# A change to a kernel

A Trainium2 kernel in raw Bass. Each change is traced through the code before it is run; then its result is given, and at the end why.

## The inputs

From the reference program:

~~~python
D_MODEL = 1024
BATCH = 1
SEQ = 512
DEPTH = 2
GRID_W = 64
CTX_LEN = 256
HEAD_DIM = 128
A_Q_HEADS = 4
A_KV_HEADS = 2
B_Q_HEADS = 4
B_KV_HEADS = 2
A_GROUP = A_Q_HEADS // A_KV_HEADS
B_GROUP = B_Q_HEADS // B_KV_HEADS
A_QW = A_Q_HEADS * HEAD_DIM
A_KVW = A_KV_HEADS * HEAD_DIM
B_QW = B_Q_HEADS * HEAD_DIM
B_KVW = B_KV_HEADS * HEAD_DIM
ATTN_SECTIONS = (A_QW, A_KVW, A_KVW, B_QW, B_KVW, B_KVW)
ATTN_IN = A_QW + 2 * A_KVW + B_QW + 2 * B_KVW
ATTN_MIX = A_QW + B_QW
ATTN_SCALE = HEAD_DIM ** -0.5
Q_BLOCK = 128
WINDOW = 128
ROPE_THETA = 10000.0
ROPE_AXIS_DIM = HEAD_DIM // 2
GLA_HEADS = 4
GLA_KEY_DIM = D_MODEL // 2
GLA_VAL_DIM = D_MODEL
GLA_DK = GLA_KEY_DIM // GLA_HEADS
GLA_DV = GLA_VAL_DIM // GLA_HEADS
GLA_IN = 2 * GLA_KEY_DIM + 2 * GLA_VAL_DIM
GLA_GATE_RANK = 16
GLA_GATE_NORM = 16.0
GLA_CHUNK = 64
D_FF = 2816
CONV_W = 3
N_ATTN_LAYERS = (DEPTH + 1) // 2
N_GLA_LAYERS = DEPTH // 2
DEEPNORM_ALPHA = (2 * DEPTH) ** 0.25
EPS = 1e-6
def setup_inputs(seed: int = 0) -> dict:
    key = jax.random.key(seed)
    ks = jax.random.split(key, 23)
    def nrm(k, shape, scale):
        return jax.random.normal(k, shape, jnp.float32) * scale
    d, f = D_MODEL, D_FF
    na, ng = N_ATTN_LAYERS, N_GLA_LAYERS
    return {
        'x': nrm(ks[0], (BATCH, SEQ, d), 1.0),
        'c': nrm(ks[1], (BATCH, d), 1.0),
        'ctx': nrm(ks[2], (BATCH, CTX_LEN, d), 1.0),
        'c_ctx': nrm(ks[3], (d,), 1.0),
        'ada_w': nrm(ks[4], (DEPTH, d, 6 * d), 0.5 * d ** -0.5),
        'ada_b': nrm(ks[5], (DEPTH, 6 * d), 0.01),
        'ln_g': 1.0 + nrm(ks[6], (DEPTH, 2, d), 0.02),
        'ln_b': nrm(ks[7], (DEPTH, 2, d), 0.02),
        'ffn_w_up': nrm(ks[8], (DEPTH, d, 2 * f), d ** -0.5),
        'ffn_conv_w': nrm(ks[9], (DEPTH, CONV_W, 2 * f), CONV_W ** -0.5),
        'ffn_conv_b': nrm(ks[10], (DEPTH, 2 * f), 0.01),
        'ffn_w_down': nrm(ks[11], (DEPTH, f, d), DEEPNORM_BETA * f ** -0.5),
        'attn_w_in': nrm(ks[12], (na, d, ATTN_IN), d ** -0.5),
        'attn_q_norm': 1.0 + nrm(ks[13], (na, HEAD_DIM), 0.02),
        'attn_k_norm': 1.0 + nrm(ks[14], (na, HEAD_DIM), 0.02),
        'attn_sink': nrm(ks[15], (na, B_Q_HEADS), 0.5),
        'attn_w_out': nrm(ks[16], (na, ATTN_MIX, d), DEEPNORM_BETA * ATTN_MIX ** -0.5),
        'gla_w_in': nrm(ks[17], (ng, d, GLA_IN), d ** -0.5),
        'gla_w_a1': nrm(ks[18], (ng, 2, d, GLA_GATE_RANK), d ** -0.5),
        'gla_w_a2': nrm(ks[19], (ng, 2, GLA_GATE_RANK, GLA_KEY_DIM), GLA_GATE_RANK ** -0.5),
        'gla_b_a': 1.0 + nrm(ks[20], (ng, 2, GLA_KEY_DIM), 0.5),
        'gla_head_norm': 1.0 + nrm(ks[21], (ng, GLA_DV), 0.02),
        'gla_w_out': nrm(ks[22], (ng, GLA_VAL_DIM, d), DEEPNORM_BETA * GLA_VAL_DIM ** -0.5),
    }
def setup_inputs(seed=0):
    import zlib
    import numpy as np
    out = dict(_drawn_inputs(seed))
    spreads = {}
    factors = {'ctx': 4.134,
     'c_ctx': 3.07,
     'ada_b': 8.0,
     'ffn_conv_b': 25.443,
     'attn_q_norm': 8.0,
     'attn_k_norm': 8.0,
     'attn_sink': 64.0,
     'gla_w_a1': 3.751,
     'gla_w_a2': 3.864,
     'gla_b_a': 3.005,
     'gla_head_norm': 46.752}
    for name, (base, spread) in spreads.items():
        noise = np.random.default_rng([zlib.crc32(name.encode()), seed]).standard_normal(out[name].shape)
        drawn = base * np.exp(spread * noise) if base else spread * noise
        out[name] = jnp.asarray(drawn.astype(out[name].dtype))
    for name, factor in factors.items():
        out[name] = (out[name] * factor).astype(out[name].dtype)
    return out
~~~

## The kernel

This version passes the check below. Parts that the changes do not touch are left out, as marked.

~~~python
from contextlib import ExitStack, nullcontext
import concourse.bass as bass
from concourse import mybir
FP32 = mybir.dt.float32
FP32R = mybir.dt.float32r
ALU = mybir.AluOpType
ACT = mybir.ActivationFunctionType
AX = mybir.AxisListType
P = 128
D_MODEL = 1024
KT = D_MODEL // P
LAT = 512
CTX = 256
TOK = LAT + CTX
# ... lines 15 to 18 left out
N_KV = 2
D_FF = 2816
FT = D_FF // P
FF_GROUPS = (8, 8, 6)
# ... lines 23 to 28 stand in the diff
ALPHA = 4 ** 0.25
EPS = 1e-6
ROPE_THETA = 10000.0
MASKED = -1e30
# ... lines 33 to 38 left out
N_FFN = 2 * FT + KT * len(FF_GROUPS)
S_GLA = S_FFN0 + N_FFN
S_GLA_Q = S_GLA + 1 + GLA_HEADS
# ... lines 42 to 62 left out
class Order:
    def __init__(self, engine, sem):
        self.engine, self.sem, self.n, self.extra = engine, sem, 0, 0
    def mark(self, instruction):
        instruction.then_inc(self.sem, 1)
        self.n += 1
        return self.n + self.extra
    def wait(self, value=None):
        self.engine.wait_ge(self.sem, self.n + self.extra if value is None else value)
# ... lines 72 to 76 left out
def trunk(nc, x_in, vec_in, rep_in, slabs_in, gates_in, first_in, ada_in, rope_in, band_in, eye_in, a2_in, level_in, out):
    ctx = ExitStack()
    with ctx:
        top = [(nc.sbuf_base + 31) // 32 * 32]
        def place(name, shape, dtype=FP32, at=None):
# ... lines 82 to 100 left out
        ada_at = top[0]
# ... lines 102 to 107 left out
        cond_rep_at = top[0]
# ... lines 109 to 122 left out
        def scratch(at, *shapes, dtype=FP32):
            got = []
            for name, shape in shapes:
                size = 4
                for n in shape:
                    size *= n
                got.append(nc.alloc_sbuf_tensor_at(name, [P, *shape], dtype, offset=at))
                at += (size + 31) // 32 * 32
            assert at <= nc.sbuf_usable_end, (shapes, at, nc.sbuf_usable_end)
            return got, at
        [qkv], _ = scratch(hid_at, ("qkv", [S_ATTN_V, TOK]))
        [rope, square_a, rope_c, rope_s, junk_a, band], _ = scratch(
            free_at, ("rope", [2, LAT]), ("square_a", [3, TOK]), ("rope_c", [2, LAT]), ("rope_s", [2, LAT]),
            ("junk_a", [KT * P]), ("band", [3 * P]))
        [v_tok, row, head_r, probs, probs_t], _ = scratch(
            free_at, ("v_tok", [TOK // P, 4 * P]), ("row", [8, 8]), ("head_r", [6, TOK // P]), ("probs", [2, TOK]),
            ("probs_t", [2, TOK]))
        [junk_o], _ = scratch(free_at + 4 * 4 * TOK, ("junk_o", [KT * P]))
        [sum1, sum2, tmp, acc_g, acc_v, hid_f, sq_t], _ = scratch(
            free_at, ("sum1", [TOK]), ("sum2", [TOK]), ("tmp", [2, TOK]), ("acc_g", [TOK]), ("acc_v", [TOK]),
            ("hid_f", [TOK]), ("sq_t", [2, TOK]))
# ... lines 144 to 154 stand in the diff
        assert q_in_end <= cond_rep_at + 8 * KT * P
        [o_buf, fold1, fold2], _ = scratch(gla_at, ("o_buf", [2, LAT]), ("fold1", [2, LAT // 2]), ("fold2", [2, LAT // 4]))
        fold0 = nc.alloc_sbuf_tensor_at("fold0", [P, 2, LAT], FP32, offset=raw_at + 3 * 4 * KT * P)
        k_tok = nc.alloc_sbuf_tensor_at("k_tok", [P, 5, P], FP32, offset=raw_at)
# ... lines 159 to 162 left out
        [level_f], _ = scratch(gla_at, ("level_f", [GLA_LEVELS, P]))
        [chunk_sum, decay], _ = scratch(sums_at, ("chunk_sum", [2, GLA_HEADS, 6]), ("decay", [2, GLA_HEADS, 6]))
        [o_hi2], at = scratch(x_at, ("o_hi2", [KT, LAT]), dtype=FP32R)
        [pairs, o_g], at = scratch(at, ("pairs", [2, LAT]), ("o_g", [2, LAT]))
        assert at <= x_at + 4 * KT * TOK
        [faded], at = scratch(x_at + 4 * KT * TOK, ("faded", [4, LAT]))
        [o_lo2], at = scratch(at, ("o_lo2", [KT, LAT]), dtype=FP32R)
        assert at <= hid_at
        [key_sides], _ = scratch(at - 2 * 4 * LAT, ("key_sides", [2, LAT]))
        x_sum = [nc.alloc_sbuf_tensor_at(f"x_sum{k}", [P, LAT], FP32, offset=w_at + 4 * KT * P * (1, 3, 0, 2)[k // 2]
                                         + 4 * LAT * (k % 2)) for k in range(KT)]
        pm = [ctx.enter_context(nc.psum_tensor(f"pm{j}", [P, 1024], FP32)) for j in range(4)]
        names = ["split_hi", "split_lo", "slab_done", "psum_free", "ada_done", "ada_taken", "rep_in", "rep_done", "rep_spread",
                 "vec_in", "const_in", "cond_done", "ones_done", "x_ready",
                 "hid_ready", "act_seq", "dve_seq", "pool_seq", "out_done", "ssq_done", "squared", "normed",
# ... lines 178 to 184 stand in the diff
                 "o_std", "o_rms", "o_scaled", "o_gated", "o_hi_done", "o_ready", "exp_sink",
                 "var_done", "std2", "less_mean", "mean_done", "rms_done", "spread", "r_done", "squared_h",
                 "x_sum", "gate_done", "gate_copied", "gate_open", "added", "sink_done", "low_v", "low_p", "ln_scaled", "stat_a", "mean_b", "stat_copied", "key_r"]
        sem = {n: ctx.enter_context(nc.semaphore(n)) for n in names}
# ... lines 189 to 206 left out
        def col(name, k=0, n=1):
            return vec[:, bass.ds(VEC[name] + k, n)]
# ... lines 209 to 218 left out
        def bank_of(src, tokens=TOK):
            return src[:, 0:LAT] if tokens == LAT else src.rearrange("p (a b) -> p a b", b=512)[:, :, 0:HALF]
        def tile_for(v, tokens=TOK):
            return v if tokens == LAT else v.rearrange("p (a b) -> p a b", b=HALF)
# ... lines 223 to 225 left out
        STATE = ((3, 0, 1, 2, 3), (0, 3, 2, 1, 0))
# ... lines 227 to 241 left out
        GATE_STEPS = {}
# ... lines 243 to 269 left out
        def growing(b, slots, right):
            m = 1 << b
            first, apart = slots
# ... lines 273 to 289 left out
        def _(sp):
            sp.dma_start(vec[:, :], vec_in).then_inc(sem["vec_in"], 16)
            sp.dma_start(cond_rep[0:1, :, :], rep_in).then_inc(sem["rep_in"], 16)
            def slab_load(s, slot):
                if not (isinstance(s, int) and s < 4):
                    sp.wait_ge(sem["split_lo"], s - 3)
                sp.dma_start(raw[slot][:, :], slabs_in[s]).then_inc(raw_in[slot], 16)
            def ada_load(n, slot, taken=None):
                sp.wait_ge(sem["ada_taken"], n - 1 if taken is None else taken)
                sp.dma_start(ada_w[slot][:, :, :].rearrange("p a b -> p (a b)"), ada_in[n]).then_inc(ada_in_sem[slot], 16)
            for m in range(KT // 2):
                for j in (2 * m + 1, 2 * m):
                    sp.dma_start(ada_w[j][:, :, :].rearrange("p a b -> p (a b)"), (first_in[m] if j % 2 == 0 else ada_in[FIRST_PAIRS[j]])).then_inc(
                        ada_first[j], 16)
                    if j % 2 == 1:
                        sp.dma_start(h_res[:, 2 * m:2 * m + 2, :], x_in[:, 2 * m:2 * m + 2, :]).then_inc(x_loaded[m], 16)
# ... lines 306 to 310 left out
            sp.dma_start(rope[:, :, :], rope_in).then_inc(sem["const_in"], 16)
# ... lines 312 to 325 left out
            sp.dma_start(eye[:, :], eye_in).then_inc(sem["const_in"], 16)
            sp.dma_start(band[:, :], band_in).then_inc(sem["const_in"], 16)
# ... lines 328 to 352 left out
            with sp.Fori(2, 12) as i:
# ... lines 354 to 356 left out
                        ada_load(2 * i + u // 2 + 19, 1 - u // 2)
            for i in range(12, 17):
                for u in range(4):
                    slab_load(4 * i + u + S_FFN0, u)
# ... lines 361 to 367 stand in the diff
            slab_load(S_GLA_OUT - 1, 0)
            def gate_load(i):
                if i < 2:
                    sp.wait_ge(sem["split_lo"], S_GLA_OUT - 3 + i)
                else:
                    sp.wait_ge(sem["gate_done"], i - 1)
                sp.dma_start(gate_raw(i)[:, :], gates_in[i]).then_inc(gate_in[i % 2], 16)
            gate_load(0)
            gate_load(1)
            sp.wait_ge(sem["ld_done"], 2 * GLA_HEADS)
            sp.dma_start(level_f[:, :, :], level_in).then_inc(sem["level_in"], 16)
            for i in range(2, KT):
                gate_load(i)
            for u in range(2):
                sp.wait_ge(sem["gate_done"], KT - 1 + u)
                slab_load(S_GLA_OUT + u, 1 + u)
            sp.wait_ge(sem["gram_done"], LEVELS * GLA_HEADS)
            slab_load(S_GLA_OUT + 2, 3)
            sp.wait_ge(sem["s_prod"], 2 * GLA_HEADS)
            sp.wait_ge(sem["q_done"], GLA_HEADS)
# ... lines 388 to 391 left out
            for n in range(KT):
                sp.wait_ge(sem["h_ready"], n + 1)
                sp.dma_start(out[:, n, :], h_res[:, n, 0:LAT]).then_inc(sem["out_done"], 16)
            sp.wait_ge(sem["out_done"], 16 * KT)
        @block.tensor
        def _(pe):
            def slab_high_first(base, u, hi, lo, tokens, tiles=KT, banks=2):
# ... lines 399 to 401 left out
                pe.wait_ge(sem["psum_free"], s + 1 - banks)
# ... lines 403 to 412 left out
            def slab(base, i, u, hi, lo, tokens, tiles=KT, ready=None, value=0, banks=2):
# ... lines 414 to 416 left out
                if not (isinstance(s, int) and s < 2):
                    pe.wait_ge(sem["psum_free"], s + 1 - banks)
# ... lines 419 to 428 left out
            def first_slabs(base, hi, lo, tokens, tiles, before=None):
                for n, (k, ready, value) in enumerate(tiles):
                    if before is not None:
                        before(n)
                    if n == 0:
                        pe.wait_ge(sem["split_lo"], base + 2)
                        if base > 0:
                            pe.wait_ge(sem["psum_free"], base)
# ... lines 437 to 448 left out
            def first_modulated(base, c, tokens):
# ... lines 450 to 452 left out
                pe.wait_ge(sem["psum_free"], base)
# ... lines 454 to 458 left out
                def low(slot, k):
# ... lines 460 to 535 left out
            for j in range(KT // 2):
                s = S_ATTN_V + j
                pe.wait_ge(sem["split_lo"], s + 1)
                for t in range(TOK // P):
                    if j == 0 and t == 2:
                        pe.wait_ge(sem["psum_free"], S_ATTN_V - 1)
                    if j == 0 and t == 4:
                        pe.wait_ge(sem["psum_free"], S_ATTN_V)
# ... lines 544 to 617 left out
            def first_down(s, tokens, tiles, hidden):
# ... lines 619 to 628 left out
                pe.wait_ge(sem["psum_free"], s - 3)
# ... lines 630 to 633 left out
                pe.wait_ge(sem["psum_free"], s - 2)
# ... lines 635 to 656 left out
                    s += KT
            ffn(S_FFN0, 0, TOK)
            stats(1)
            def logits(j):
# ... lines 661 to 673 stand in the diff
                if n == 1:
                    slab_high_first(S_GLA, n + 1, x_hi, x_lo, TOK)
                elif n > 1:
                    slab(S_GLA, 0, n + 1, x_hi, x_lo, TOK if n < GLA_HEADS else LAT)
# ... lines 678 to 680 left out
            def value_slab(g, j):
# ... lines 682 to 684 left out
                for t in range(TOK // P):
                    if (g, j, t) == (0, 0, 0):
                        pe.wait_ge(sem["psum_free"], S_GLA_Q)
                    if (g, j, t) == (0, 0, 2):
                        pe.wait_ge(sem["psum_free"], S_GLA_V - 1)
# ... lines 690 to 698 stand in the diff
                        k = 2 * j + kk
                        for x, w in ((x_hi, w_hi), (x_hi, w_lo), (x_lo, w_hi)):
                            last = pe.matmul(value_bank(g, t), x[:, k, t * P:(t + 1) * P], w[slot][:, 4 * P * kk:4 * P * (kk + 1)],
                                             start=(k == 0 and x is x_hi and w is w_hi), stop=(k == KT - 1 and x is x_lo))
# ... lines 703 to 766 left out
            def gate_tiles(step_):
                if step_ not in GATE_STEPS:
                    return
                i, first, end = GATE_STEPS[step_]
# ... lines 771 to 812 left out
        def _(act):
            order = Order(act, sem["act_seq"])
            def split(s, slot):
                act.wait_ge(raw_in[slot % 4], 16 * (s // 4 + 1) if isinstance(s, int) else s)
                act.activation(w_hi[slot % 2][:, :], raw[slot % 4][:, :], ACT.Copy).then_inc(sem["split_hi"], 1)
            def step(base, i, u, evacuate, first=False, ahead=True, out=None):
                s = base + u + 4 * i
                act.wait_ge(sem["slab_done"], s + 1)
                src = pm[(base + u) % 2 if out is None else out]
                if first:
                    evacuate(s, i, u, src)
                nxt = base + u + 2
                if ahead and not (isinstance(s, int) and s + 2 >= N_SLABS):
                    act.wait_ge(raw_in[nxt % 4], 16 * (nxt // 4 + 1) + 16 * i)
                    act.activation(w_hi[nxt % 2][:, :], raw[nxt % 4][:, :], ACT.Copy).then_inc(sem["split_hi"], 1)
                if not first:
                    evacuate(s, i, u, src)
            act.wait_ge(sem["vec_in"], 16)
            act.activation(cond[:, :, :].rearrange("p a b -> p (a b)"), col("cond", 0, 2 * KT), ACT.Silu).then_inc(
# ... lines 832 to 837 left out
            def modulate(n, c, tokens):
# ... lines 839 to 849 left out
                if n >= 1:
                    act.wait_ge(sem["mod_f"], KT * (c + 1) + n + 1)
                    act.activation(x_hi[:, n, 0:tokens], mod_t[:, n % 4, 0:tokens], ACT.Copy).then_inc(sem["x_hi_done"], 1)
            def high_part(n, first, tokens):
                act.wait_ge(sem["mod_f"], first + n + 1)
                act.activation(x_hi[:, n, 0:tokens], mod_t[:, n % 4, 0:tokens], ACT.Copy).then_inc(sem["x_hi_done"], 1)
# ... lines 856 to 865 left out
            def copy_qkv(s, i, u, src):
                act.activation(tile_for(qkv[:, bass.ds(s, 1), :].rearrange("p a b -> p (a b)")), bank_of(src), ACT.Copy).then_inc(sem["psum_free"], 1)
# ... lines 868 to 877 left out
            def copy_attn_value(t):
                act.activation(v_tok[:, t, :], attn_value_bank(t), ACT.Copy).then_inc(sem["v_copied"], 1)
# ... lines 880 to 886 left out
            act.sem_inc(sem["psum_free"], N_ATTN_IN - S_ATTN_V)
            def copy_turned(n):
                width = len(UNITS[n]["tiles"]) * P
                act.wait_ge(sem["turned"], n + 1)
                act.activation(probs_t[:, n % 2, 0:width], pm[n % 3][:, 0:width], ACT.Copy).then_inc(sem["turn_copied"], 1)
            def out_hi(n):
                u = UNITS[n]
                act.wait_ge(sem["pv_done"], n + 1)
                act.activation(x_hi[:, u["out"], u["q0"]:u["q0"] + P], weighed(n), ACT.Copy).then_inc(
                    sem["o_hi"], 1)
            def exponentiate(n):
# ... lines 898 to 905 left out
                if u["sink"] is not None:
                    act.activation(r[:, 3:4], col("sink", u["sink"]), ACT.Exp, bias=r[:, 1:2], scale=-1.0).then_inc(
# ... lines 908 to 920 left out
            def residual_phase(base, layer, part, tokens, norm=None, after=None):
# ... lines 922 to 924 left out
                def evacuate(s, i, u, src):
# ... lines 926 to 936 left out
                    last.then_inc(sem["psum_free"], 1)
# ... lines 938 to 953 left out
            def norm_phase(c, tokens):
                act.wait_ge(sem["var_done"], c + 1)
                n = tokens // P
                act.activation(small[:, 2, 0:n], small[:, 1, 0:n], ACT.Sqrt, bias=col("eps")).then_inc(sem["std2"], 1)
                if c == 3:
                    for n in range(KT):
                        act.wait_ge(sem["centred"], KT * c + n + 1)
                        act.activation(h_res[:, n, 0:tokens], h_res[:, n, 0:tokens], ACT.Identity, bias=col("ln_b", KT * c + n),
                                       scale=col("ln_g", KT * c + n)).then_inc(sem["h_ready"], 1)
# ... lines 963 to 968 left out
            def ffn(base, layer, tokens):
                s0 = base
                done = FT * layer
                for g, tiles in enumerate(FF_GROUPS):
                    for part in ([range(1), act.Fori(1, tiles // 2)] if g == 0 else [act.Fori(0, tiles // 2)]):
                      with nullcontext(0) if isinstance(part, range) else part as i:
                        for u in range(4):
                            def evacuate(s, i, u, src):
# ... lines 977 to 980 left out
                                act.wait_ge(sem["acc_free"], pair + 1)
# ... lines 982 to 985 left out
                                if u % 2 == 1:
                                    act.wait_ge(sem["psum_free"], s)
                                    act.activation(acc_g[:, 0:tokens], acc_g[:, 0:tokens], ACT.Silu).then_inc(
                                        sem["silu_done"], 1)
                                    act.wait_ge(sem["acc_free"], pair + 2)
                                    act.activation(hid_hi[:, bass.ds(2 * i + u // 2, 1), 0:tokens],
                                                   hid_f[:, 0:tokens].rearrange("p (a b) -> p a b", a=1), ACT.Copy).then_inc(sem["hid_split"], 1)
                            step(s0, i, u, evacuate, out=u)
                    done += tiles
                    s0 += 2 * tiles
                    residual_phase(s0, layer, G2, tokens, norm=None if g < 2 else 1 + 2 * layer,
                                   after=None if g else 2 * layer)
                    s0 += KT
# ... lines 999 to 1007 stand in the diff
                both_ways = (2 * h, 2 * h + 1)
                for j in both_ways:
                    act.wait_ge(sem["logit_done"], j + 1)
                    if j >= 2:
                        act.wait_ge(sem["ld_done"], j - 1)
                    act.activation(soft[:, j % 2, :], pm[2 + j % 2][:, 0:TOK], ACT.Abs, bias=col("b_a", j)).then_inc(
                        sem["abs_done"], 1)
                for j in both_ways:
                    act.wait_ge(sem["abs_done"], j + 1)
                    order.mark(act.activation(soft[:, j % 2, :], soft[:, j % 2, :], ACT.Exp, scale=-1.0))
                order.wait()
                for j in both_ways:
                    act.activation(soft[:, j % 2, :], soft[:, j % 2, :], ACT.Ln, bias=1.0).then_inc(sem["log_done"], 1)
            def take_query(s, i, u, src):
                act.activation(gla_q[:, u - 1 - GLA_HEADS, :], src[:, 0:LAT], ACT.Copy, scale=P ** -0.5).then_inc(sem["psum_free"], 1)
# ... lines 1023 to 1027 left out
            act.wait_ge(sem["ld_done"], 2 * GLA_HEADS)
# ... lines 1029 to 1033 left out
            act.activation(chunk_sum[:, :, :, :].rearrange("p a b c -> p (a b c)"),
                           chunk_sum[:, :, :, :].rearrange("p a b c -> p (a b c)"), ACT.Copy, scale=INV).then_inc(
# ... lines 1036 to 1040 left out
            def copy_value(g, t):
                act.activation(gla_v[:, t, 4 * P * g:4 * P * (g + 1)], value_bank(g, t), ACT.Copy).then_inc(sem["v_copied"], 1)
# ... lines 1043 to 1057 left out
            act.sem_inc(sem["psum_free"], 8)
# ... lines 1059 to 1069 left out
            def copy_keys(q):
# ... lines 1071 to 1076 left out
                act.activation(k_tok[:, 4, :], turned_key(4), ACT.Copy).then_inc(sem["k_copied"], 1)
            def set_keys(h):
# ... lines 1079 to 1082 left out
                act.activation(faded[:, 1:3, :], gla_k[:, h:h + 1, 0:LAT].to_broadcast([P, 2, LAT]), ACT.Copy).then_inc(
# ... lines 1084 to 1098 left out
            def keep_queries(h):
# ... lines 1100 to 1102 left out
                act.activation(*two_queries(True), ACT.Copy).then_inc(sem["q_kept"], 1)
            def diagonal(h):
# ... lines 1105 to 1112 left out
                act.activation(pairs[:, h % 2, :], level_bank(n), ACT.Copy, scale=2.0).then_inc(sem["level_used"], 1)
# ... lines 1114 to 1119 left out
            def output_std(h):
# ... lines 1121 to 1123 left out
                act.activation(head_std[:, :], head_bank, ACT.Sqrt, bias=col("eps"), scale=1.0 / (2 * P)).then_inc(
                    sem["o_std"], 1)
            def finish_head(h):
                for vt in range(2):
                    act.wait_ge(sem["o_scaled"], 2 * h + vt + 1)
                    act.activation(o_hi2[:, 2 * h + vt, :], o_buf[:, vt, :], ACT.Copy).then_inc(sem["o_hi_done"], 1)
            def copy_gate(step_):
                if step_ in GATE_READY:
                    i = GATE_READY[step_]
                    act.wait_ge(sem["gate_done"], i + 1)
                    act.activation(gla_g[:, i, :], gate_bank, ACT.Copy).then_inc(sem["gate_copied"], 1)
# ... lines 1135 to 1199 left out
        def _(dve):
# ... lines 1201 to 1205 left out
            def step(base, i, u, evacuate=None, first=False, ahead=True, out=None):
                s = base + u + 4 * i
                src = pm[(base + u) % 2 if out is None else out]
                if first:
                    evacuate(s, i, u, src)
                if ahead and not (isinstance(s, int) and s + 2 >= N_SLABS):
                    rest(s + 2, base + u + 2)
                if evacuate is not None and not first:
                    evacuate(s, i, u, src)
            dve.memset(mean_w[:, :], 1.0 / D_MODEL).then_inc(sem["ones_done"], 1)
            dve.memset(ones[:, :], 1.0).then_inc(sem["ones_done"], 1)
            dve.memset(acc_g[:, 0:1], 0.0).then_inc(sem["acc_free"], 1)
# ... lines 1218 to 1276 left out
                dve.wait_ge(sem["psum_free"], h + 1)
# ... lines 1278 to 1363 left out
            def residual_phase(base, tokens, scale, norm=None, beside=None, per=0, after=None):
                first = done[0]
# ... lines 1366 to 1368 left out
                def evacuate(s, i, u, src):
                    n = 4 * i + u
                    dve.wait_ge(sem["psum_free"], s + 1)
                    old = scale if after is None else scaled_ln[:, after, 0, bass.ds(n, 1)]
                    dve.scalar_tensor_tensor(tile_of(n, tokens), tile_of(n, tokens), old,
                                             tmp[:, u % 2 if not isinstance(n, int) else n % 2, 0:tokens],
                                             ALU.mult, ALU.add).then_inc(sem["residual"], 1)
                    if norm is not None and n < KT - 1:
                        dve.wait_ge(sem["residual"], first + n + 1)
                        if not (norm == 0 and n == 0):
                            dve.wait_ge(sem["added"], (KT - 1) * norm + n)
                        dve.tensor_tensor(sum1[:, 0:tokens], sum1[:, 0:tokens], tile_of(n, tokens), ALU.add).then_inc(
                            sem["added"], 1)
                if norm is not None:
                    for j in range(8):
                        step(base + j, 0, 0, lambda s, i, u, src, j=j: evacuate(s, 0, j, src),
                             first=norm is not None and j == 7)
# ... lines 1386 to 1400 left out
            def fuse(c):
# ... lines 1402 to 1411 left out
                order.wait()
                order.mark(dve.tensor_tensor(fused[:, 1, :, :], fused[:, 1, :, :],
                                             mods[:, layer, shift_:shift_ + KT, :], ALU.add))
                order.wait()
            def norm_phase(c, tokens):
# ... lines 1417 to 1422 left out
                dve.tensor_tensor(small[:, 0, 0:n], pm[0][:, 0:n], stat_a[:, 0, 0:n], ALU.add).then_inc(sem["mean_done"], 1)
                dve.wait_ge(sem["mean_done"], c + 1)
                order.mark(dve.tensor_tensor(small[:, 1, 0:n], small[:, 0, 0:n], small[:, 0, 0:n], ALU.mult))
                order.wait()
                order.mark(dve.tensor_tensor(small[:, 1, 0:n], stat_a[:, 1, 0:n], small[:, 1, 0:n], ALU.subtract))
                order.wait()
                dve.wait_ge(sem["stat_done"], c + 1)
                dve.tensor_tensor(small[:, 1, 0:n], pm[1][:, 0:n], small[:, 1, 0:n], ALU.add).then_inc(
# ... lines 1431 to 1434 left out
                for n in range(KT + 2):
                    if n < KT:
                        dve.tensor_tensor(h_res[:, n, 0:tokens], h_res[:, n, 0:tokens], spread_m(0, tokens),
                                          ALU.subtract).then_inc(sem["less_mean"], 1)
# ... lines 1439 to 1444 left out
                    if c < 3 and n - 3 in LOW_ON_VECTOR:
# ... lines 1446 to 1448 left out
                        dve.tensor_tensor(x_lo[:, k, 0:tokens], mod_t[:, k % 4, 0:tokens], x_hi[:, k, 0:tokens].bitcast(FP32),
                                          ALU.subtract).then_inc(sem["low_v"], 1)
# ... lines 1451 to 1455 left out
            def ffn(base, layer, tokens):
                s0 = base
                done = FT * layer
                for g, tiles in enumerate(FF_GROUPS):
# ... lines 1460 to 1465 left out
                    with nullcontext(0) if unrolled else dve.Fori(0, tiles // 2) as i0:
                      for i in range(tiles // 2) if unrolled else (i0,):
                        if not unrolled:
                            order.enter(i, 4 + per)
                        for u in range(4):
                            def evacuate(s, i, u, src):
# ... lines 1472 to 1484 left out
                                order.wait()
# ... lines 1486 to 1489 left out
                                last.then_inc(sem["psum_free"], 1)
                                if u % 2 == 1:
                                    dve.wait_ge(sem["psum_free"], s + 1)
                                    dve.wait_ge(sem["silu_done"], pair + 1)
                                    dve.tensor_tensor(hid_f[:, 0:tokens], acc_g[:, 0:tokens], acc_v[:, 0:tokens],
                                                      ALU.mult).then_inc(sem["acc_free"], 1)
                                    dve.wait_ge(sem["hid_split"], pair + 1)
                                    dve.tensor_tensor(hid_lo[:, bass.ds(2 * i + u // 2, 1), 0:tokens].rearrange("p a b -> p (a b)"),
                                                      hid_f[:, 0:tokens],
                                                      hid_hi[:, bass.ds(2 * i + u // 2, 1), 0:tokens].rearrange("p a b -> p (a b)").bitcast(FP32),
                                                      ALU.subtract).then_inc(sem["hid_ready"], 1)
# ... lines 1501 to 1513 left out
            order.mark(dve.memset(restart[:, :], 1.0))
            order.wait()
            order.mark(dve.memset(chunks(restart[:, :])[:, :, 0:1], 0.0))
            def decays(j):
                z, h = j // GLA_HEADS, j % GLA_HEADS
# ... lines 1519 to 1526 stand in the diff
                order.mark(dve.tensor_tensor_scan(cum[:, 1 - z, h, :], restart[:, :], clipped[:, :], 0.0, ALU.mult, ALU.add))
                order.wait()
                last = dve.tensor_copy(chunk_sum[:, z, h, :].unsqueeze(2), chunks(cum[:, 1 - z, h, :])[:, :, P - 1:P])
                if z == 1:
                    order.mark(last)
# ... lines 1532 to 1538 stand in the diff
                    decays(n)
                    decays(n + 1)
            for n in range(KT - 2):
                step(S_GLA_V, n // 4, n % 4)
            def join(k):
                dve.tensor_tensor(x_sum[k][:, :], x_hi[:, k, 0:LAT].bitcast(FP32), x_lo[:, k, 0:LAT].bitcast(FP32),
                                  ALU.add).then_inc(sem["x_sum"], 1)
            def step_raw(h):
# ... lines 1547 to 1554 left out
                dve.scalar_tensor_tensor(chunks(fold0[:, 0, :])[:, :, P - 1:P], chunk_sum[:, 1, h, 0:LAT // P].unsqueeze(2), 16.0,
                                         sums[:, 0, :, P - 1:P], ALU.mult, ALU.subtract).then_inc(sem["step_raw"], 1)
# ... lines 1557 to 1587 left out
            def fade_queries(h):
# ... lines 1589 to 1592 left out
                to, _ = two_queries(False)
                own, other = growing(GLA_LEVELS - 1, (0, 3), 0)
                dve.tensor_tensor(to, own, other, ALU.mult).then_inc(sem["q_done"], 1)
            def scan(q):
# ... lines 1597 to 1600 left out
                for j in range(5):
                    n = 5 * q + j
                    dst, src = state(z, STATE[z][j]), state_sum(j)
                    if j == 0:
                        dve.tensor_copy(dst, src).then_inc(sem["s_done"], 1)
                    else:
                        dve.wait_ge(sem["s_done"], n)
                        c = SCAN[z][j]
                        dve.scalar_tensor_tensor(dst, state(z, STATE[z][j - 1]), decay[:, z, h, c:c + 1], src,
                                                 ALU.mult, ALU.add).then_inc(sem["s_done"], 1)
# ... lines 1611 to 1627 left out
            def output_low(h):
                for vt in range(2):
                    dve.wait_ge(sem["o_hi_done"], 2 * h + vt + 1)
                    dve.tensor_tensor(o_lo2[:, 2 * h + vt, :], o_buf[:, vt, :], o_hi2[:, 2 * h + vt, :].bitcast(FP32),
                                      ALU.subtract).then_inc(sem["o_ready"], 1)
# ... lines 1633 to 1655 left out
            dve.wait_ge(sem["level_in"], 16)
            dve.tensor_copy(level[:, :, :], level_f[:, :, :]).then_inc(sem["level_done"], 1)
            dve.wait_ge(sem["level_done"], 1)
# ... lines 1659 to 1705 left out
        def _(pool):
            order = Order(pool, sem["pool_seq"])
            def low_part(c, tokens):
                for n in LOW_ON_GPSIMD:
                    pool.wait_ge(sem["x_hi_done"], KT * (c + 1) + n + 1)
                    pool.wait_ge(sem["mod_f"], KT * (c + 1) + n + 1)
                    pool.tensor_tensor(x_lo[:, n, 0:tokens], mod_t[:, n % 4, 0:tokens], x_hi[:, n, 0:tokens].bitcast(FP32),
                                       ALU.subtract).then_inc(sem["low_p"], 1)
            for s in range(N_ATTN_IN):
                if s < 6:
                    pool.wait_ge(sem["psum_free"], s + 1)
# ... lines 1717 to 1719 left out
            def sums_phase(c, tokens):
                order.mark(pool.memset(sum2[:, 0:tokens], 0.0))
                order.wait()
                for n in range(KT - 1):
# ... lines 1724 to 1726 left out
                    pool.tensor_tensor(sum2[:, 0:tokens], sum2[:, 0:tokens], sq_t[:, n % 2, 0:tokens],
                                       ALU.add).then_inc(sem["summed"], 1)
# ... lines 1729 to 1781 left out
def _slabs(attn_w_in, attn_w_out, gla_w_in, gla_w_a1, gla_w_out, ffn_w_up, ffn_w_down):
    import numpy as np
    def cut(w, n, rows=None):
        w = w[:, n * P:(n + 1) * P] if rows is None else w[rows[0] * P:rows[1] * P, n * P:(n + 1) * P]
        full = np.zeros((KT * P, P), w.dtype)
# ... lines 1787 to 1790 left out
    def ffn(layer):
        got, first = [], 0
        for tiles in FF_GROUPS:
            for j in range(first, first + tiles):
                got += [cut(ffn_w_up[layer], j), cut(ffn_w_up[layer], FT + j)]
            got += [cut(ffn_w_down[layer], n, (first, first + tiles)) for n in range(KT)]
            first += tiles
# ... lines 1798 to 1804 stand in the diff
    return np.stack(got), np.stack([cut(gla_w_in[0], n) for n in range(16, 24)])
def _columns(a):
    return a.reshape(-1, P).T
def kernel(x, c, ctx, c_ctx, ada_w, ada_b, ln_g, ln_b, ffn_w_up, ffn_conv_w, ffn_conv_b, ffn_w_down,
           attn_w_in, attn_q_norm, attn_k_norm, attn_sink, attn_w_out,
           gla_w_in, gla_w_a1, gla_w_a2, gla_b_a, gla_head_norm, gla_w_out):
    import numpy as np
    import concourse.bacc as bacc
    from concourse.bass_utils import run_bass_kernel_spmd
    arrays = _arrays(np, x, c, ctx, c_ctx, ada_w, ada_b, ln_g, ln_b, ffn_w_up, ffn_conv_w, ffn_conv_b, ffn_w_down,
                     attn_w_in, attn_q_norm, attn_k_norm, attn_sink, attn_w_out,
                     gla_w_in, gla_w_a1, gla_w_a2, gla_b_a, gla_head_norm, gla_w_out)
# ... lines 1817 to 1824 left out
def _arrays(np, x, c, ctx, c_ctx, ada_w, ada_b, ln_g, ln_b, ffn_w_up, ffn_conv_w, ffn_conv_b, ffn_w_down,
            attn_w_in, attn_q_norm, attn_k_norm, attn_sink, attn_w_out,
            gla_w_in, gla_w_a1, gla_w_a2, gla_b_a, gla_head_norm, gla_w_out):
    tokens = np.concatenate([x[0], ctx[0]], axis=0)
    cond = np.stack([_columns(c[0]), _columns(c_ctx)], axis=-1).reshape(P, 2 * KT)
    vec = np.concatenate([
        cond, _columns(ada_b), _columns(ln_g), _columns(ln_b), _columns(ffn_conv_w), _columns(ffn_conv_b),
        _columns(attn_q_norm), _columns(attn_k_norm), np.broadcast_to(attn_sink, (P, N_HEADS)),
        _columns(gla_b_a), _columns(gla_head_norm), np.full((P, 1), EPS, np.float32)], axis=1)
    ada = ada_w.reshape(2, D_MODEL, ADA_TILES // 2, 2, P).transpose(0, 2, 4, 3, 1).reshape(ADA_TILES, P, 2 * KT * P)
    first_ada = ada_w[0].reshape(KT, P, ADA_TILES // 2, 2, P).transpose(2, 1, 3, 0, 4).reshape(
        ADA_TILES // 2, P, 2 * KT * P)[0:KT // 2]
    cond_rep = np.stack([c[0], c_ctx]).reshape(1, 2, D_MODEL)
# ... lines 1838 to 1843 stand in the diff
    freq = freq.astype(np.float32)
    angle = np.concatenate([(t // GRID_W).astype(np.float32)[:, None] * freq,
                            (t % GRID_W).astype(np.float32)[:, None] * freq], axis=-1).T
    rope = np.stack([np.concatenate([np.cos(angle)] * 2), np.concatenate([np.sin(angle), -np.sin(angle)])], axis=1)
    q, k = np.arange(P)[:, None], np.arange(3 * P)[None, :] - P
    band = np.where(np.abs(k - q) <= WINDOW, 0.0, MASKED)
    first, second = np.arange(P)[:, None], np.arange(P)[None, :]
    level = []
    for b in range(GLA_LEVELS):
        m = 1 << b
        pair = (first // (2 * m) == second // (2 * m)) & (first // m != second // m)
# ... lines 1855 to 1861 left out
~~~

## The check

Each version is built for the chip and then run in the instruction-level simulator with its race detector on. The run must end, and the outputs must be finite and agree with the reference within bounds. A version can fail by a data race, a semaphore race, a deadlock, NaN or inf, wrong values, a read of memory that it has not written, or a refusal by the build. The simulator fills memory that was never written with NaN and refuses most reads of bytes that still belong to an earlier tile.

## Change 1, to the kernel above

~~~diff
--- before.py
+++ after.py
@@ -23,6 +23,7 @@
 CONV_W = 3
 GLA_HEADS = 4
 GLA_RANK = 16
+LOW_ROWS = 2 * GLA_RANK
 GLA_CHUNK = 128
 GLA_LEVELS = 7
 ATTN_SCALE = HEAD_DIM ** -0.5
@@ -144,11 +145,13 @@
         [mod_t], _ = scratch(free_at + 2 * 4 * TOK, ("mod_t", [4, TOK]))
         [junk_f], _ = scratch(free_at + 7 * 4 * TOK, ("junk_f", [KT * P]))
         [gla_v, cum], _ = scratch(hid_at, ("gla_v", [TOK // P, 8 * P]), ("cum", [2, GLA_HEADS, TOK]))
-        [a2, restart], _ = scratch(ada_at, ("a2", [2, GLA_HEADS * P]), ("restart", [TOK]))
+        [a2, restart], at = scratch(ada_at, ("a2", [2, GLA_HEADS * P]), ("restart", [TOK]))
+        [a2_parts], _ = scratch(at, ("a2_parts", [2, GLA_HEADS * P]), dtype=FP32R)
         [gla_g], _ = scratch(ada_at, ("gla_g", [KT, LAT]))
         [gla_k, gla_q], gla_at = scratch(free_at, ("gla_k", [GLA_HEADS, TOK]), ("gla_q", [GLA_HEADS, LAT]))
         [soft], _ = scratch(gla_at, ("soft", [2, TOK]))
-        [clipped, low], _ = scratch(cond_rep_at, ("clipped", [TOK]), ("low", [TOK]))
+        [clipped], at = scratch(cond_rep_at, ("clipped", [TOK]))
+        [low_parts], _ = scratch(at, ("low_parts", [TOK]), dtype=FP32R)
         [k_out], k_out_end = scratch(cond_rep_at, ("k_out", [TOK]))
         level = nc.alloc_sbuf_tensor_at("level", [P, GLA_LEVELS, P], mybir.dt.uint8, offset=k_out_end)
         [q_in], q_in_end = scratch(k_out_end + GLA_LEVELS * P, ("q_in", [2, LAT]))
@@ -178,7 +181,7 @@
                  "roped", "rope_p", "attn_value", "v_copied", "value_made", "score_done", "shift_done", "exp_done",
                  "probs_done", "turned", "turn_copied", "pv_done", "pv_copied", "o_hi", "residual", "summed",
                  "stat_done", "h_ready", "mod_f", "x_hi_done", "centred", "std_done", "lin_done", "silu_done",
-                 "acc_free", "hid_split", "a2_in", "level_in", "level_done", "low_done", "logit_done",
+                 "acc_free", "hid_split", "a2_in", "level_in", "level_done", "low_done", "low_rounded", "a2_rounded", "a2_done", "clipped", "logit_done",
                  "abs_done", "log_done", "ld_done", "step_raw", "step_exp", "folded", "k_grown", "q_grown", "k_merged", "keys_set", "q_set", "q_kept", "gram_done",
                  "level_used", "q_done", "k_diff", "k_exp", "k_done", "k_turned",
                  "k_copied", "s_prod", "s_done", "decay_done", "o_done", "o_sq", "o_ssq",
@@ -361,7 +364,7 @@
                     if u % 2 == 1 and 2 * i + u // 2 + 19 < ADA_TILES:
                         ada_load(2 * i + u // 2 + 19, 1 - u // 2)
             sp.wait_ge(sem["ada_taken"], ADA_TILES)
-            sp.dma_start(a2[0:2 * GLA_RANK, :, :], a2_in).then_inc(sem["a2_in"], 16)
+            sp.dma_start(a2[0:3 * LOW_ROWS, :, :], a2_in).then_inc(sem["a2_in"], 16)
             with sp.Fori(23, S_GLA_OUT // 4) as i:
                 for u in range(4):
                     slab_load(4 * i + u, u)
@@ -661,13 +664,13 @@
                 z, h = j // GLA_HEADS, j % GLA_HEADS
                 if j == 0:
                     pe.wait_ge(sem["low_done"], 1)
-                    pe.wait_ge(sem["a2_in"], 16)
+                    pe.wait_ge(sem["a2_done"], 1)
                     pe.wait_ge(sem["centred"], 2 * KT)
                 if j >= 2:
-                    pe.wait_ge(sem["ld_done"], j - 1)
+                    pe.wait_ge(sem["clipped"], j - 1)
                 for a, b in HALVES:
-                    last = pe.matmul(pm[2 + j % 2][:, a:b], a2[0:2 * GLA_RANK, z, h * P:(h + 1) * P],
-                                     low[0:2 * GLA_RANK, a:b], start=True, stop=True)
+                    last = pe.matmul(pm[2 + j % 2][:, a:b], a2_parts[0:3 * LOW_ROWS, z, h * P:(h + 1) * P],
+                                     low_parts[0:3 * LOW_ROWS, a:b], start=True, stop=True)
                 last.then_inc(sem["logit_done"], 1)
             first_modulated(S_GLA, 1, TOK)
             for n in range(2 * GLA_HEADS):
@@ -690,9 +693,9 @@
                     if (g, j, t) == (0, 0, 3):
                         pe.wait_ge(sem["psum_free"], S_GLA_V)
                     if (g, j, t) == (0, 0, 4):
-                        pe.wait_ge(sem["ld_done"], 2 * GLA_HEADS - 1)
+                        pe.wait_ge(sem["clipped"], 2 * GLA_HEADS - 1)
                     if (g, j, t) == (1, 0, 0):
-                        pe.wait_ge(sem["ld_done"], 2 * GLA_HEADS)
+                        pe.wait_ge(sem["clipped"], 2 * GLA_HEADS)
                     if (g, j) == (1, 0) and t >= 2:
                         pe.wait_ge(sem["v_copied"], TOK // P + (1, 4, 2, 3)[t - 2])
                     for kk in range(2):
@@ -999,9 +1002,12 @@
             ffn(S_FFN0, 0, TOK)
             norm_phase(1, TOK)
             def take_low(s, i, u, src):
-                act.activation(tile_for(low[0:2 * GLA_RANK, :]), bank_of(src[0:2 * GLA_RANK, :]), ACT.Copy).then_inc(sem["psum_free"], 1)
-                act.wait_ge(sem["psum_free"], s + 1)
-                act.sem_inc(sem["low_done"], 1)
+                act.activation(tile_for(low_parts[0:3 * LOW_ROWS, :]), bank_of(src[0:3 * LOW_ROWS, :]), ACT.Copy).then_inc(
+                    sem["low_rounded"], 1)
+                act.wait_ge(sem["low_done"], 1)
+                act.sem_inc(sem["psum_free"], 1)
+            act.wait_ge(sem["a2_in"], 16)
+            act.activation(a2_parts[0:3 * LOW_ROWS, :, :], a2[0:3 * LOW_ROWS, :, :], ACT.Copy).then_inc(sem["a2_rounded"], 1)
             def take_key(s, i, u, src):
                 act.activation(tile_for(gla_k[:, u - 1, :]), bank_of(src), ACT.Copy).then_inc(sem["psum_free"], 1)
             def softplus(h):
@@ -1519,8 +1525,9 @@
                 dve.wait_ge(sem["abs_done"], j + 1)
                 if j >= 1:
                     dve.wait_ge(sem["ld_done"], j)
-                order.mark(dve.tensor_scalar(clipped[:, :], pm[2 + j % 2][:, 0:TOK], col("b_a", j), 0.0, ALU.add, ALU.min))
-                order.wait()
+                dve.tensor_scalar(clipped[:, :], pm[2 + j % 2][:, 0:TOK], col("b_a", j), 0.0, ALU.add, ALU.min).then_inc(
+                    sem["clipped"], 1)
+                dve.wait_ge(sem["clipped"], j + 1)
                 dve.wait_ge(sem["log_done"], j + 1)
                 order.mark(dve.tensor_tensor(clipped[:, :], clipped[:, :], soft[:, j % 2, :], ALU.subtract))
                 order.wait()
@@ -1532,7 +1539,16 @@
                     order.wait()
                     last = dve.tensor_tensor(cum[:, 1 - z, h, :], cum[:, 1 - z, h, :], clipped[:, :], ALU.subtract)
                 last.then_inc(sem["ld_done"], 1)
-            step(S_GLA, 0, 0)
+            dve.wait_ge(sem["a2_rounded"], 1)
+            hi_lo = slice(2 * LOW_ROWS, 3 * LOW_ROWS)
+            dve.tensor_tensor(a2_parts[hi_lo, :, :], a2[hi_lo, :, :], a2_parts[hi_lo, :, :].bitcast(FP32), ALU.subtract).then_inc(
+                sem["a2_done"], 1)
+            def lower_low(s, i, u, src):
+                rows = slice(LOW_ROWS, 2 * LOW_ROWS)
+                dve.wait_ge(sem["low_rounded"], 1)
+                dve.tensor_tensor(tile_for(low_parts[rows, :]), bank_of(src[rows, :]), tile_for(low_parts[rows, :]).bitcast(FP32),
+                                  ALU.subtract).then_inc(sem["low_done"], 1)
+            step(S_GLA, 0, 0, lower_low, first=True)
             for n in range(2 * GLA_HEADS):
                 step(S_GLA, 0, n + 1)
                 if n % 2 == 0:
@@ -1798,7 +1814,7 @@
         return got
     value_cols = np.concatenate([attn_w_in[0][:, n * P:(n + 1) * P] for n in ATTN_COLS[12:]], axis=1)
     got = [cut(attn_w_in[0], n) for n in ATTN_COLS[:12]] + values(value_cols) + [cut(attn_w_out[0], n) for n in range(KT)] + ffn(0)
-    rank = np.concatenate([gla_w_a1[0, 0], gla_w_a1[0, 1]], axis=1)
+    rank = np.concatenate([gla_w_a1[0, 0], gla_w_a1[0, 1]] * 3, axis=1)
     got += [cut(rank, 0)] + [cut(gla_w_in[0], n) for n in (*range(4, 8), *range(0, 4))]
     got += values(gla_w_in[0][:, 8 * P:12 * P]) + values(gla_w_in[0][:, 12 * P:16 * P])
     got += [cut(gla_w_out[0], n) for n in range(KT)] + ffn(1)
@@ -1838,6 +1854,7 @@
     a2 = np.zeros((2 * GLA_RANK, 2, GLA_HEADS * P), np.float32)
     for z in range(2):
         a2[z * GLA_RANK:(z + 1) * GLA_RANK, z] = gla_w_a2[0, z]
+    a2 = np.concatenate([a2] * 3)
     slabs, gates = _slabs(attn_w_in, attn_w_out, gla_w_in, gla_w_a1, gla_w_out, ffn_w_up, ffn_w_down)
     t = np.arange(LAT)
     freq = np.power(np.float32(ROPE_THETA), -np.arange(HEAD_DIM // 4, dtype=np.float32) * 2.0 / (HEAD_DIM // 2))
~~~

### Trace

1. The diff, in order:
   - `LOW_ROWS = 32`.
   - `a2_parts` FP32R `[2, 512]` placed after `a2` and `restart`. `low` becomes `low_parts`, FP32R, after `clipped`.
   - Semaphores `low_rounded`, `a2_rounded`, `a2_done`, `clipped`.
   - The `a2` DMA covers 96 rows.
   - PE logits read `a2_parts`/`low_parts` rows 0:96, wait on `a2_done`, and wait on `clipped` instead of `ld_done`.
   - `value_slab` waits on `clipped` 7 and 8.
   - ACT `take_low` rounds 96 rows, and ACT rounds `a2`.
   - DVE `decays` increments `clipped`. DVE subtracts rows 64:96 of `a2` and rows 32:64 of the low tile.
   - Host: `rank` and `a2` are repeated three times.

2. Space. `a2` takes 2*512*4 = 4096 B and `restart` 3072 B, so `a2_parts` occupies `ada_at`+7168 to +11264. `gla_g` at the same base takes 8*512*4 = 16384 B, so the end stays inside a range already used. `low_parts` has the size and offset that `low` had, `cond_rep_at`+3072 to +6144, and `cond_rep` itself covers 8192 B. No new limit is approached.

3. Does `a2_parts` overwrite ada weights still to be read? One ada slot is 2*8*128*4 = 8192 B, so the new tile straddles slots 0 and 1. ACT writes it after `act.wait_ge(sem["a2_in"], 16)`. SP issues that DMA only after `sp.wait_ge(sem["ada_taken"], ADA_TILES)`. Every ada tile is taken by then, which closes this for the ada slots. The same chain puts the low tile's new rows 32:96 after the last use of `cond_rep`.

4. Later aliases of these bytes. `gla_g` tiles 3 to 5 cover `a2_parts`. ACT passes `act.wait_ge(sem["ld_done"], 2 * GLA_HEADS)` before the gates are copied, and `ld_done` 8 follows `abs_done` 8, which follows `logit_done` 8. All PE reads are over. `level` starts at `cond_rep_at`+3072, over `low_parts`. Its DMA source is awaited through `level_in`, itself issued after `ld_done` 8. Closed.

5. Operands and values. After rounding, `a2_parts` rows 0:32, 32:64 and 64:96 all hold hi. DVE turns 64:96 into `a2 - hi`. Low rows 0:32 and 64:96 hold hi, and DVE turns 32:64 into lo. The K=96 contraction gives hi*hi + hi*lo(low) + lo(a2)*hi, the three-term split the slabs use. Host `rank` is 32 columns times 3, so output rows 32:64 and 64:96 carry the same low values as rows 0:32. `np.concatenate([a2] * 3)` gives 96 rows, matching the DMA slice. The body of `cut` past `np.zeros((KT * P, P))` and the DRAM declaration of `a2_in` are left out. The former 32-column slab was padded to 128 too.

6. Legality. The matmul operands both start at partition 0. Both are FP32R and written through FP32R outputs by ACT or DVE. For the DVE subtract on `a2`, both SBUF inputs start at 64, so the quadrant hang the Trainium skill describes for unlike start quadrants has no instance. The low subtract has one PSUM input and one SBUF input at partition 32, within the one-PSUM-input limit. The outputs go to SBUF.

7. Who writes before the reads? PE waits `a2_done` 1. That increment sits on the DVE subtract, which follows `dve.wait_ge(sem["a2_rounded"], 1)`, so ACT's rows 0:64 are also complete. PE waits `low_done` 1, set by `lower_low` after `low_rounded` 1. Rows 0:96 are all covered. The in-place reads are of completed ACT writes.

8. PSUM `pm[0]` for slab `S_GLA`. With 16 attention input slabs, 8 output slabs and `N_FFN` = 44 + 24 = 68, `S_GLA` = 92, so the slab lands in `pm[0]`. ACT waits `slab_done` 93, reads, and signals `low_rounded`. DVE reads only then, so the two readers never share the bank at one time. ACT frees it with `act.wait_ge(sem["low_done"], 1)` then `act.sem_inc(sem["psum_free"], 1)`. Slab 94, the next in `pm[0]`, waits `psum_free` 93. That closes it against PE's write.

9. Is the bare `sem_inc` an unsafe release? It runs on the sequencer and does not itself wait for engine completion. Here the preceding wait on `low_done` proves that both the DVE read and, through `low_rounded`, the ACT read are complete. Earlier `psum_free` increments lie before `norm_phase(1)`, whose statistics depend on them. The next ones come from ACT activations issued behind it. The value 93 can be met one way only.

10. Is there a cycle? ACT: `norm_phase(1)`, `a2_in`, `a2_rounded`, slab 92 step. In that step ACT first splits slab 94, whose load needs `split_lo` 91, reached before. Then it signals `low_rounded` and waits `low_done`. DVE: `norm_phase(1)`, `a2_rounded`, subtract, `lower_low` waiting `low_rounded`, then `rest(94)`. ACT never needs `rest(94)` before `low_rounded`. SP issues the `a2` DMA before slab 92's load, which ACT's look-ahead from slab 90 already needed, so `a2_in` does arrive. Slab 93's low part was made one or more steps earlier, at slab 91. No cycle.

11. `clipped` for `ld_done` on the logit banks. At j=2 PE waits `clipped` 1, meaning j=0 was clipped; at j=5, `clipped` 4, meaning j=3; at j=7, `clipped` 6, meaning j=5. The second reader of that bank is ACT's `ACT.Abs`. Could PE overwrite it before Abs reads? DVE runs `dve.wait_ge(sem["abs_done"], j + 1)` before the clip, so `clipped` j+1 implies Abs j is complete. After the clip DVE reads only `clipped`, `soft`, `restart` and `cum`, all SBUF. Closed.

12. The value tiles. (0,0,4) waits `clipped` 7, covering j=6 in `pm[2]`; (1,0,0) waits 8, covering j=7 in `pm[3]`. What else did the old wait order? PE writes PSUM only, and the SBUF copies into `gla_v` are ACT's, behind its own `ld_done` 8 wait. The bank map of `value_bank` is left out, but each new wait ends the same bank's reads as the old one did.

13. SBUF reuse in `decays`. The next clip overwrites the `clipped` tensor after `dve.wait_ge(sem["ld_done"], j)`. `soft` is refilled after `ld_done` j-1 on ACT. Both are unchanged. The clip's result is read after `clipped` j+1, incremented by that instruction and by no other, so the same-engine read-after-write is guarded. Removing `order.mark` lowers `Order.n` together with the real increments, so later waits still match.

14. Weighing. No fault was found. The riskiest new access is PE's earlier overwrite of `pm[2 + j % 2]` under `clipped`, closed by the `abs_done` wait before the clip. Next is the `pm[0]` release by `sem_inc`, closed by `low_done`. What remains is in left-out lines: the `a2_in` declaration and other tenants of the ada range. The forecast is that it passes.

Verdict before the run: it passes the check (chance of passing: 87 in 100).

### Result

The version passed the check. It also gave the right result on a Trainium2 chip.

## Why change 1 passed

A near version failed with a semaphore race:

~~~text
SemaphoreRace: DVE (I-11927) waits for semaphore $103 psum_free >= 93, which can be met by DVE (I-11925) (incremented it to 93) and also by Activation (I-8705) (incremented it to 94): on hardware the wait may pass after either.
~~~

From that version to this one:

~~~diff
--- before.py
+++ after.py
@@ -1005,4 +1005,6 @@
                 act.activation(tile_for(low_parts[0:3 * LOW_ROWS, :]), bank_of(src[0:3 * LOW_ROWS, :]), ACT.Copy).then_inc(
                     sem["low_rounded"], 1)
+                act.wait_ge(sem["low_done"], 1)
+                act.sem_inc(sem["psum_free"], 1)
             act.wait_ge(sem["a2_in"], 16)
             act.activation(a2_parts[0:3 * LOW_ROWS, :, :], a2[0:3 * LOW_ROWS, :, :], ACT.Copy).then_inc(sem["a2_rounded"], 1)
@@ -1546,7 +1548,5 @@
                 dve.wait_ge(sem["low_rounded"], 1)
                 dve.tensor_tensor(tile_for(low_parts[rows, :]), bank_of(src[rows, :]), tile_for(low_parts[rows, :]).bitcast(FP32),
-                                  ALU.subtract).then_inc(sem["psum_free"], 1)
-                dve.wait_ge(sem["psum_free"], s + 1)
-                dve.sem_inc(sem["low_done"], 1)
+                                  ALU.subtract).then_inc(sem["low_done"], 1)
             step(S_GLA, 0, 0, lower_low, first=True)
             for n in range(2 * GLA_HEADS):
~~~

The likeliest break is the release of `pm[0]` after slab 92, which now has two readers: the ACT rounding and the DVE subtract.

In the near version the DVE subtract itself raised `psum_free` to 93, and DVE then waited for `psum_free` >= 93 before raising `low_done`. ACT did not wait for that subtract. It could go on to its next evacuation, likely `take_key` for slab 93, and add its own increment (the message's I-8705, to 94 in the recorded order). If ACT's increment came first, the count would reach 93 with the subtract unfinished. `low_done`, and PE's write of slab 94 into `pm[0]`, could then go ahead too early. That order was not run.

Here the subtract raises `low_done`, which nothing else increments. ACT runs `act.wait_ge(sem["low_done"], 1)` before `act.sem_inc(sem["psum_free"], 1)`, so 93 follows both reads and ACT's later increment is ordered behind it.

The deciding rule comes from the message: a wait must not be satisfiable by an increment from another engine that is unordered with the intended one. The PSUM page of the Trainium skill adds that a sequencer increment is no completion signal. The `low_done` wait supplies the completion.

The trace in hindsight. Steps 8 and 9 decided it: the `low_done` wait precedes the bare increment, and 93 "can be met one way only". The recount agrees: 16 + 8 + 68 = 92 for `S_GLA`, slab 94 waits 93, and the message also names 93. `a2_parts` ends at 11264 B, inside the 16384 B of `gla_g`. Step 12 rested on the left-out `value_bank`, step 10 on left-out step calls, step 5 on the unprinted rest of `cut` and the `a2_in` declaration, and step 3 on the unprinted placement of the ada slots. The simulator pass settles those doubts for the check, and the reported chip run gave the right result.

To carry over. When a PSUM bank gains a second reader on another engine, check that the shared release count is raised only after both reads, and that no wait on that count can be met by the other engine's next, unordered increment.
